# A change to a kernel

A Trainium2 kernel in raw Bass. Each change is traced through the code before it is run; then its result is given, and at the end why.

## The inputs

From the reference program:

~~~python
D_MODEL = 1024
BATCH = 1
SEQ = 256
DEPTH = 1
GRID_W = 64
CTX_LEN = 256
FNET_DIM = 512
FNET_GROUPS = 4
FNET_GROUP_DIM = FNET_DIM // FNET_GROUPS
HG_DIM = 512
HG_HEADS = 4
HG_HEAD_DIM = HG_DIM // HG_HEADS
HG_CHUNK = 16
D_FF = 2816
CONV_K = 3
N_MOD = 6
EPS = 1e-6
OFF_FNET = 0
OFF_Q = OFF_FNET + FNET_DIM
OFF_FF = OFF_Q + HG_DIM
OFF_FB = OFF_FF + HG_DIM
OFF_I = OFF_FB + HG_DIM
OFF_G = OFF_I + HG_DIM
OFF_GA = OFF_G + HG_DIM
OFF_GB = OFF_GA + D_MODEL
IN_DIM = OFF_GB + D_MODEL
N_MEM = 256
MIX_WIDTH = D_MODEL
POOL_WIDTH = MIX_WIDTH // 2
POOL_GROUPS = 4
POOL_GROUP_DIM = POOL_WIDTH // POOL_GROUPS
POOL_WINDOWS = (2, 4, 8, 16)
GLA_VALUE_WIDTH = MIX_WIDTH - POOL_WIDTH
GLA_KEY_WIDTH = GLA_VALUE_WIDTH // 2
GLA_HEADS = 4
GLA_DK = GLA_KEY_WIDTH // GLA_HEADS
GLA_DV = GLA_VALUE_WIDTH // GLA_HEADS
GLA_GATE_RANK = 16
GLA_GATE_NORMALIZER = 16.0
GLA_CHUNK = 64
OFF_Q_2 = POOL_WIDTH
OFF_K = OFF_Q_2 + GLA_KEY_WIDTH
OFF_V = OFF_K + GLA_KEY_WIDTH
def setup_inputs(seed=0):
    out = dict(first_inputs(seed))
    for name, value in second_inputs(seed + 1).items():
        if name != "x":
            out[name + "_2"] = value
    return out
def setup_inputs(seed=0):
    import zlib
    import numpy as np
    out = dict(_drawn_inputs(seed))
    spreads = {}
    factors = {'ctx': 3.802,
     'c_ctx': 3.253,
     'hg_lb': 8.0,
     'hg_onorm_g': 3.762,
     'ffn_conv_b': 7.614,
     'gk_b_2': 3.334,
     'gla_norm_w_2': 2.92,
     'norm_xattn_w_2': 8.0,
     'norm_mem_w_2': 6.968,
     'ffn_conv_b_2': 45.449,
     'norm_ffn_w_2': 8.0}
    for name, (base, spread) in spreads.items():
        noise = np.random.default_rng([zlib.crc32(name.encode()), seed]).standard_normal(out[name].shape)
        drawn = base * np.exp(spread * noise) if base else spread * noise
        out[name] = jnp.asarray(drawn.astype(out[name].dtype))
    for name, factor in factors.items():
        out[name] = (out[name] * factor).astype(out[name].dtype)
    return out
~~~

## The kernel

This version passes the check below. Parts that the changes do not touch are left out, as marked.

~~~python
import itertools
import numpy as np
import concourse.bass as bass
from concourse import mybir
from contextlib import ExitStack
F32 = mybir.dt.float32
F32R = mybir.dt.float32r
U8 = mybir.dt.uint8
ALU = mybir.AluOpType
ACT = mybir.ActivationFunctionType
AX = mybir.AxisListType.X
KT = 8
L = 256
# ... lines 14 to 30 left out
IN_Q, IN_FF, IN_G, IN_GA = 4, 8, 20, 24
# ... lines 32 to 44 left out
AHEAD = ("down", "w_out2", "wo")
# ... lines 46 to 65 left out
    def ffn(up, down, beside=()):
# ... lines 67 to 82 left out
    for kind, n in FILL:
# ... lines 84 to 118 left out
NCH = len(CHUNKS)
INDEX = {(name, n, k0): j for j, (name, n, k0, _) in enumerate(CHUNKS)}
def ch(name, n, k0=0):
    return INDEX[name, n, k0]
LAST_IN = ("w_in", IN_GA + 15)
def low_by():
    out = []
    for j, (name, n, _, _) in enumerate(CHUNKS):
        if name == "up" and n in (0, 1, NFF):
            out.append("dve")
        elif (name == "up2" and n in (0, 1, NFF)) or (name, n) == ("down2", NFF - 2):
            out.append("dve")
        elif name in ("up", "down", "up2", "down2") or (name == "wk" and n in (4, 5)) or (name == "wv" and n < 2):
            out.append("pool")
        elif (name, n) == ("w_in2", 16):
            out.append("pool")
        elif j <= ch("w_in", IN_Q + 3):
            out.append("dve")
        elif j <= ch(*LAST_IN):
            out.append("dve")
        elif name in ("w_a", "w_b") or (name == "w_out" and n == 0):
# ... lines 140 to 149 left out
    def up(self, event):
        assert self.order[self.n] == event, (event, self.order[self.n])
        self.n += 1
        return self.sem
# ... lines 154 to 156 left out
    def up(self):
        self.n += 1
        return self.sem
# ... lines 160 to 162 left out
    def wait_ge(self, signal, event):
        if signal is None:
            return
        value = event if isinstance(signal, Steps) else signal.at[event]
        if self.passed.get(id(signal), 0) < value:
            self.e.wait_ge(signal.sem, value)
            self.passed[id(signal)] = value
class Ring:
    def __init__(self, n):
        self.until, self.n, self.slot = [(None, None)] * n, 0, {}
    def take(self, key, signal, event):
        assert key not in self.slot, key
        i = self.n % len(self.until)
        self.n += 1
        free, self.until[i] = self.until[i], (signal, event)
        self.slot[key] = i
        return i, free
# ... lines 180 to 182 left out
def program(nc, D):
    with ExitStack() as ctx:
        M = {}
        def put(name, kb, shape, dt=F32):
            M[name] = nc.alloc_sbuf_tensor_at(name, shape, dt, offset=MEM0 + int(kb * 1024))
# ... lines 188 to 216 left out
        put("sq", 84, [128, 2, 512])
        put("ht", 88, [128, 2, 512])
        Z = 94
        put("maskf", Z + 100, [128, 1280])
        put("ada_sc", Z + 44, [128, 8, 8, 256])
        put("arow", Z + 108, [128, 2, 256])
# ... lines 223 to 230 stand in the diff
        put("kk", Z + 48, [128, 2, 2, 4, L])
        put("near", 88, [128, 4, L])
        put("T", Z + 56, [128, 2048])
        put("mh", Z + 48, [128, 8, L], F32R)
        put("ml", Z + 56, [128, 8, L], F32R)
        put("Q2", Z + 64, [128, 2, 4, L])
        put("qx", Z + 72, [128, 4, L])
        put("V", Z + 76, [128, 4, 512])
        put("gab", Z + 84, [128, 16, L])
# ... lines 240 to 244 left out
        put("Gs", Z + 100, [128, 4, L])
# ... lines 246 to 294 left out
        banks = [psum[:, i, :] for i in range(8)]
        def signal(name, events=(0,), step=1):
            return Signal(ctx.enter_context(nc.semaphore(f"s_{name}")), events, step)
        def landed(name, events=(0,)):
            return signal(f"l_{name}", events, 16)
        class S:
# ... lines 301 to 310 left out
            chunk = signal("chunk", range(NCH))
# ... lines 312 to 327 left out
            hi = signal("hi", range(NCH))
# ... lines 329 to 335 left out
            hch = signal("hch", range(KT))
# ... lines 337 to 343 left out
            gab = signal("gab", range(16))
            sqo = signal("sqo", ("h0", "h1", "g0", "g1"))
            fm = signal("fm", [("PP", g) for g in range(4)] + [("hi", g) for g in range(4)])
            ybh = signal("ybh", range(2))
            memx = signal("memx", [(v, k) for k in MEM_ORDER for v in ("sq", "scaled", "hi")])
# ... lines 349 to 356 left out
            xh = signal("xh", [(name, j) for name in AHEAD for j in range(8)])
# ... lines 358 to 378 left out
            hcl = signal("hcl", range(KT))
# ... lines 380 to 383 left out
            pick = signal("pick", SCAN)
            upd = signal("upd", range(7))
            Qf = signal("Qf")
            Gs = signal("Gs", range(4))
            on = signal("on", [(f, h) for f in range(2) for h in range(4)])
            yb = signal("yb", [(0, n) for n in range(2)] + [(1, h) for h in range(4)])
            fml = signal("fml", range(4))
# ... lines 391 to 396 stand in the diff
            sums = signal("sums", [(name, j) for name in RESIDUALS for j in range(1, 8)])
            hn = signal("hn", range(8))
            h2l = signal("h2l", range(8))
            taps = signal("taps", FTILES)
            glu = signal("glu", FPAIRS)
            gl = signal("gl", FPAIRS)
# ... lines 403 to 431 left out
        lin_ring, aux_ring = Ring(4), Ring(4)
        def col(name, i=0, n=1):
            return vec[:, VOFF[name] + i:VOFF[name] + i + n]
        def lin_bank(key):
            return banks[lin_ring.slot[key]]
# ... lines 437 to 441 left out
        def lo(j):
            return (S.lo_dve if LOW_BY[j] == "dve" else S.lo_pool), j
# ... lines 444 to 468 left out
        def up_bank(f, i):
            return banks[gate_bank[i]] if f else lin_bank((f, i))
# ... lines 471 to 482 left out
        def last_chunk(kind, n):
            if kind == "fnet":
                return ch("w_in_t", 2 * n + 1)
            return ch("w_in", (IN_G if kind == "g" else IN_GA) + n)
# ... lines 487 to 533 left out
        def pe(e):
            w = Engine(e)
            def weights(c):
                return tuple(x[:, c % HL, :].rearrange("p (k n) -> p k n", k=8) for x in (whi, wlo))
            def lin(name, n, ps, x, free=(None, None), beside=None, late=False):
                c = ch(name, n)
                wh, wl = weights(c)
                xh, xl, high, high_event, low, low_event = x
                w.wait_ge(*free)
                w.wait_ge(S.hi, c)
                for k in range(KTILES[name]):
                    w.wait_ge(high, high_event(k))
                    e.matmul(ps, wh[:, k, :], xh(k), start=k == 0, stop=False)
                    if not late:
                        w.wait_ge(*lo(c))
                        e.matmul(ps, wl[:, k, :], xh(k), start=False, stop=False)
                    w.wait_ge(low, low_event(k))
                    t = e.matmul(ps, wh[:, k, :], xl(k), start=False, stop=k == KTILES[name] - 1 and not late)
                    if beside and k == 2:
                        beside()
                if late:
                    w.wait_ge(*lo(c))
                    for k in range(KTILES[name]):
                        t = e.matmul(ps, wl[:, k, :], xh(k), start=False, stop=k == KTILES[name] - 1)
                t.then_inc(S.chunk.up(c))
            def lins(columns, x, lag):
                xh, xl, high, high_event, low, low_event = x
                cs = [ch(name, n) for name, n, _, _ in columns]
                for c, (_, _, _, free) in zip(cs, columns):
                    w.wait_ge(*free)
                    w.wait_ge(S.hi, c)
                for k in range(KT + lag):
# ... lines 566 to 572 left out
                    if k >= lag:
                        for c, (_, _, ps, _) in zip(cs, columns):
                            w.wait_ge(*lo(c))
                            t = e.matmul(ps, weights(c)[1][:, k - lag, :], xh(k - lag), start=False,
                                         stop=k - lag == KT - 1)
                            if k - lag == KT - 1:
                                t.then_inc(S.chunk.up(c))
            def lin_parts(columns, x, cut, between=None, one_bank=False):
                xh, xl, high, high_event, low, low_event = x
                for part in (range(cut), range(cut, KT)):
                    for name, n, ps, free in columns:
                        c = ch(name, n)
                        wh, wl = weights(c)
                        w.wait_ge(*free)
                        w.wait_ge(S.hi, c)
# ... lines 588 to 593 left out
                        w.wait_ge(*lo(c))
                        for k in part:
                            t = e.matmul(ps, wl[:, k, :], xh(k), start=False, stop=k == KT - 1, skip_group_check=one_bank)
                        if part[-1] == KT - 1:
                            t.then_inc(S.chunk.up(c))
                        elif between and name == columns[0][0] and n == columns[0][1]:
                            between()
            def lin_tok(name, n, outs, x, frees):
                xh, xl, high, high_event, low, low_event = x
                for half in range(2):
                    c = ch(name, 2 * n + half)
                    wh, wl = (v[:, c % HL, :].rearrange("p (k n) -> p k n", n=256) for v in (whi, wlo))
                    w.wait_ge(S.hi, c)
                    for m in range(2 * len(outs)):
# ... lines 608 to 611 left out
                        for k4 in range(4):
                            k = 4 * half + k4
                            w.wait_ge(high, high_event(k))
                            e.matmul(ps, xh(k)[:, sl], wh[:, k4, :], start=k == 0 and m % 2 == 0, stop=False,
                                     skip_group_check=True)
                            w.wait_ge(low, low_event(k))
                            e.matmul(ps, xl(k)[:, sl], wh[:, k4, :], start=False, stop=False, skip_group_check=True)
                        w.wait_ge(*lo(c))
                        for k4 in range(4):
                            k = 4 * half + k4
                            t = e.matmul(ps, xh(k)[:, sl], wl[:, k4, :], start=False, stop=k == KT - 1,
                                         skip_group_check=True)
                    t.then_inc(S.chunk.up(c))
            def lin_rows(name, chunks, last, outs, x, frees, ready):
                xh, xl, high, high_event, low, low_event = x
                for n in chunks:
                    c = ch(name, n)
                    wh, wl = (v[:, c % HL, :].rearrange("p (k n) -> p k n", n=512) for v in (whi, wlo))
                    w.wait_ge(S.hi, c)
                    for m, ps in enumerate(outs):
# ... lines 632 to 640 left out
                        w.wait_ge(*lo(c))
# ... lines 642 to 646 left out
                    t.then_inc(S.chunk.up(c))
# ... lines 648 to 664 left out
            hc_x = (lambda k: M["hch"][:, k, 0:L], lambda k: M["hcl"][:, k, 0:L],
                    S.hch, lambda k: k, S.hcl, lambda k: k)
            mn = (lambda k: M["mnh"][:, k, :], lambda k: M["mnl"][:, k, :],
                  S.memx, lambda k: ("hi", k), S.mnl, lambda k: k)
            def of(hi, lo, high, high_event, low, low_event):
                return (lambda k: M[hi][:, k, :], lambda k: M[lo][:, k, :], high, high_event, low, low_event)
            def ahead(name):
                return of("h2h", "h2l", S.xh, lambda k: (name, k), S.xl, lambda k: (name, k))
# ... lines 673 to 680 left out
            for half in range(2):
                t = e.matmul(banks[2 + half], one_row, M["crow"][:, half * 512:half * 512 + 512], start=True, stop=True)
                lin_ring.until[2 + half] = (S.rowc, "cb")
# ... lines 684 to 702 left out
            for j in range(TOGETHER):
                slot, free = lin_ring.take(("ff", j), S.sgf, j)
                columns.append((ch("w_in", IN_FF + j), banks[slot][:, :], free))
            xh, xl, high, high_event, low, low_event = hc_all
            def step(k, which, between=None, lag=2):
                for c, ps, free in (columns[j] for j in which):
                    if k == 0:
                        w.wait_ge(*free)
                        w.wait_ge(S.hi, c)
                    w.wait_ge(high, high_event(k))
                    e.matmul(ps, weights(c)[0][:, k, :], xh(k), start=k == 0, stop=False)
                if between:
                    between()
                for c, ps, _ in (columns[j] for j in which):
                    if k >= lag:
                        w.wait_ge(*lo(c))
                        e.matmul(ps, weights(c)[1][:, k - lag, :], xh(k - lag), start=False, stop=False)
                for c, ps, _ in (columns[j] for j in which):
                    w.wait_ge(low, low_event(k))
                    e.matmul(ps, weights(c)[0][:, k, :], xl(k), start=False, stop=False)
                if k == KT - 1:
                    for c, ps, _ in (columns[j] for j in which):
                        for k in range(KT - lag, KT):
                            t = e.matmul(ps, weights(c)[1][:, k, :], xh(k), start=False, stop=k == KT - 1)
                        t.then_inc(S.chunk.up(c))
# ... lines 728 to 731 left out
            for i in range(2):
                w.wait_ge(S.ssx, f"half{i}")
                for m in range(4):
                    t = e.matmul(banks[6][:, m:m + 1], M["sqs"][:, 4 * i, m * 128:m * 128 + 128], ones[:, 0:1],
                                 start=i == 0 and m == 0, stop=i == 1, skip_group_check=True)
# ... lines 737 to 769 left out
            for i in range(4):
                aux_ring.until[i] = (S.hcl, KT - 1)
            for j in range(TOGETHER, 8):
                slot, free = lin_ring.take(("ff", j), S.sgf, j)
                lin("w_in", IN_FF + j, banks[slot][:, :], hc_all, free, late=j < TOGETHER + 2)
            slots = [lin_ring.take(("V", m), S.V, m) for m in range(4)]
            lin_rows("w_in_t", range(4, 8), 7, [banks[s] for s, _ in slots], hc_all, [f for _, f in slots],
                     [("V", m) for m in range(3)])
            for h in range(4):
                slot, free = lin_ring.take(("q", h), S.qx, h)
                lin("w_in", IN_Q + h, banks[slot][:, 0:L], hc_x, free)
            fnet = []
            def filler(kind, n):
                if kind == "fnet":
                    if n == 0:
# ... lines 785 to 793 stand in the diff
                    slot, free = aux_ring.take(("kcT", d, s), S.kcT, 2 * d + s)
                    w.wait_ge(*free)
                    for h in range(4):
                        t = e.transpose(banks[4 + slot][:, h * 128:h * 128 + 128],
                                        M["kk"][:, 1, d, h, s * 128:s * 128 + 128], ident[:, :])
                    t.then_inc(S.keyT.up(2 * d + s))
            for kind, n in BESIDE[0]:
                filler(kind, n)
# ... lines 802 to 833 left out
            for v in range(7):
# ... lines 835 to 846 left out
                for i, (kind, n) in enumerate(BESIDE[v + 1]):
                    if v == 6 and i == 2:
                        halves()
                    filler(kind, n)
# ... lines 851 to 870 left out
            for g in range(4):
                slot, free = lin_ring.take(("tok", g), S.fm, ("PP", g))
# ... lines 873 to 879 left out
            for g in range(4):
                slot, free = lin_ring.take(("dim", g), S.fml, g)
# ... lines 882 to 887 left out
            fm = of("fmh", "fml", S.fm, lambda k: ("hi", k), S.fml, lambda k: k)
            yb = of("ybh", "ybl", S.ybh, lambda k: k // 2, S.ybl, lambda k: k // 2)
            merged = of("mh", "ml", S.mh, lambda k: k, S.ml, lambda k: k)
            for j in range(8):
                slot, free = lin_ring.take(("w_a", j), S.ga, j)
                lin("w_a", j, banks[slot][:, 0:L], fm, free)
                slot, free = lin_ring.take(("w_b", j), S.ml, j)
                lin("w_b", j, banks[slot][:, 0:L], yb, free)
            def residual(name, x, turns=0, cut=KT - 1, between=None):
                columns = []
                for j in range(turns):
                    slot, free = lin_ring.take((name, j), S.xnew, (name, j))
# ... lines 900 to 902 left out
                for j in range(turns, 8):
                    slot, free = lin_ring.take((name, j), S.xnew, (name, j))
                    lin(name, j, banks[slot][:, 0:L], x, free, late=j < 3)
            def mem_key(j, beside=None):
                slot, free = lin_ring.take(("wk", j), S.kT, j)
                lin("wk", j, banks[slot][:, 0:L], mn, free, beside)
# ... lines 909 to 926 left out
            def lin_wide(name, n, ps, free, beside=None):
                c = ch(name, n)
                wh, wl = weights(c)
                w.wait_ge(*free)
                w.wait_ge(S.hi, c)
                for k in range(KT):
                    w.wait_ge(S.xh, ("wo", k))
# ... lines 934 to 938 left out
                w.wait_ge(*lo(c))
                for k in range(KT):
                    t = e.matmul(ps[:, 0:L], wl[:, k, :], M["h2"][:, k, 0, :], start=False, stop=k == KT - 1,
                                 skip_group_check=True)
                t.then_inc(S.chunk.up(c))
# ... lines 944 to 957 left out
            def slab(f, down, k):
                c = ch(down, k)
                wh, wl = weights(c)
                gh, gl = M["gh"][:, k % GRING, :], M["gl"][:, k % GRING, :]
                w.wait_ge(S.hi, c)
                w.wait_ge(S.gh, (f, k))
                for j in range(8):
# ... lines 965 to 969 left out
                    w.wait_ge(*lo(c))
# ... lines 971 to 975 left out
                t.then_inc(S.chunk.up(c))
            def slabs(f, down, ks):
                for k in ks:
                    w.wait_ge(S.hi, ch(down, k))
                    w.wait_ge(S.gh, (f, k))
                for j in range(8):
                    ps = down_at(f, j)
                    for k in ks:
                        c = ch(down, k)
                        wh, wl = weights(c)
                        gh, gl = M["gh"][:, k % GRING, :], M["gl"][:, k % GRING, :]
                        e.matmul(ps, wh[:, j, :], gh, start=False, stop=False, skip_group_check=True)
                        w.wait_ge(*lo(c))
# ... lines 989 to 991 left out
                        if j == 7:
                            t.then_inc(S.chunk.up(c))
# ... lines 994 to 997 left out
            def slab_rows(ks):
                for k in ks:
                    w.wait_ge(S.hi, ch("down2", k))
                    w.wait_ge(S.gh, (1, k))
                for b in range(4):
# ... lines 1003 to 1011 left out
                    for k in ks:
                        c = ch("down2", k)
                        wh, wl = whi[:, c % HL, cols], wlo[:, c % HL, cols]
# ... lines 1015 to 1018 left out
                        w.wait_ge(*lo(c))
                        t = e.matmul(y_at(b), gh, wl, start=False, stop=k == NFF - 1, skip_group_check=True)
                        if b == 3:
                            t.then_inc(S.chunk.up(c))
# ... lines 1023 to 1170 left out
        def act(e):
            w = Engine(e)
            at = [0]
            def splits(upto):
                for j in range(at[0], min(upto, NCH)):
                    name, n, k0, k1 = CHUNKS[j]
                    w.wait_ge(S.w[j % RAW], j)
                    if j >= HL:
                        w.wait_ge(S.chunk, j - HL)
                    e.activation(whi[:, j % HL, 0:(k1 - k0) * 128], raw[:, j % RAW, 0:(k1 - k0) * 128],
                                 ACT.Copy).then_inc(S.hi.up(j))
# ... lines 1182 to 1184 left out
            def by_row(key, out, bank):
                w.wait_ge(S.spread, key)
                e.activation(out, bank, ACT.Copy).then_inc(S.by_row.up(key))
# ... lines 1188 to 1199 left out
            def mem_step(k):
# ... lines 1201 to 1210 left out
                e.activation(ht, memT[:, k, :], ACT.Copy,
                             scale=col("norm_mem_w_2", k)).then_inc(S.memx.up(("scaled", k)))
                w.wait_ge(S.memx, ("scaled", k))
                e.activation(M["mnh"][:, k, :], ht, ACT.Copy).then_inc(S.memx.up(("hi", k)))
            def mem_key(j):
                splits(ch("wk", j) + HL)
                w.wait_ge(S.chunk, ch("wk", j))
                w.wait_ge(S.ada, 47)
                e.activation(M["kT"][:, j, :], lin_bank(("wk", j))[:, 0:L], ACT.Copy).then_inc(S.kT.up(j))
            def mem_value(n):
                splits(ch("wv", 2 * n) + HL)
                splits(ch("wv", 2 * n + 1) + HL)
                w.wait_ge(S.chunk, ch("wv", 2 * n + 1))
                w.wait_ge(S.inv, "mem")
                for m in range(2):
                    e.activation(M["vM"][:, m, n * 256:n * 256 + 256], lin_bank(("wv", n))[:, m * 256:m * 256 + 256],
                                 ACT.Copy, scale=rc("mem")[:, m:m + 1]).then_inc(S.vM.up((n, m)))
# ... lines 1228 to 1248 left out
            e.activation(M["cb"][:, :], c_rows, ACT.Copy).then_inc(S.rowc.up("cb"))
# ... lines 1250 to 1252 left out
            def row(k):
# ... lines 1254 to 1256 left out
                e.activation(M["arow"][:, k % 2, :], mod_row(k), ACT.Copy).then_inc(S.arow.up(k))
            def operand(k):
                w.wait_ge(S.modk, k)
                w.wait_ge(S.xr, k)
                if k > 1:
                    w.wait_ge(S.hcl, k - 2)
# ... lines 1263 to 1266 left out
                e.activation(M["hch"][:, k, :], ht_bank(k), ACT.Copy).then_inc(S.hch.up(k))
# ... lines 1268 to 1279 left out
            for j in range(8):
                c = ch("w_in", IN_FF + j)
                splits(c + HL)
                w.wait_ge(S.chunk, c)
                w.wait_ge(*sq_free["ff", j])
                e.activation(sq_at(("ff", j)), lin_bank(("ff", j))[:, :], ACT.Sigmoid).then_inc(S.sgf.up(j))
# ... lines 1286 to 1288 left out
            for m in range(4):
                w.wait_ge(*((S.tokens, ("V", m)) if m < 3 else (S.chunk, ch("w_in_t", 7))))
                e.activation(M["V"][:, m, :], lin_bank(("V", m))[:, :], ACT.Copy).then_inc(S.V.up(m))
            for h in range(4):
                c = ch("w_in", IN_Q + h)
                splits(c + HL)
                w.wait_ge(S.chunk, c)
                w.wait_ge(*sq_free["q", h])
                e.activation(sq_at(("q", h))[:, 0:L], lin_bank(("q", h))[:, 0:L], ACT.Sigmoid).then_inc(S.sg.up(("q", h)))
            for d in range(2):
                for s in range(2):
                    w.wait_ge(S.keyT, 2 * d + s)
                    e.activation(M["kcT"][:, d, s, :, :], heads_of(aux_bank(("kcT", d, s))[:, :]),
                                 ACT.Copy).then_inc(S.kcT.up(2 * d + s))
            for d in range(2):
                w.wait_ge(S.state, d)
                e.activation(M["S0"][:, d, :, :], heads_of(aux_bank(("S0", d))[:, :]), ACT.Copy).then_inc(S.S0.up(d))
            def near(v):
                w.wait_ge(*((S.score, (v - 1, 1)) if v else (S.fk, ("k", 7))))
                if v:
                    w.wait_ge(S.upd, v - 1)
                for odd in range(2):
                    out, src = (x.rearrange("p h (n a c) -> p (h n) a c", a=2, c=1 << v)[:, :, odd, :]
                                for x in (M["near"], M["kk"][:, 0, odd, :, :]))
# ... lines 1313 to 1318 stand in the diff
                if kind == "fnet":
                    splits(c - 1 + HL)
                splits(c + HL)
                ps = lin_bank((kind, n))
                if kind == "fnet":
                    w.wait_ge(S.mask, 0)
                    for m in range(2 * n):
                        w.wait_ge(*((S.chunk, c) if m else (S.tokens, "fnet")))
                        e.activation(M["FN"][:, m, :], lin_bank(("fnet", m))[:, :], ACT.Copy).then_inc(S.FN.up(m))
                    continue
                w.wait_ge(S.chunk, c)
                if kind == "g":
# ... lines 1331 to 1339 stand in the diff
                    w.wait_ge(*sq_free["heads", f, n])
                    e.activation(sq_at(("heads", f, n)), aux_bank(("o", f, n))[:, :],
                                 ACT.Square).then_inc(S.sqo.up(names[n]))
                for n in range(2):
                    w.wait_ge(S.total, names[n])
                    root(names[n], aux_bank(names[n])[:, 0:4])
            def yb_high(n):
                w.wait_ge(S.yb, (0, n))
                e.activation(M["ybh"][:, 2 * n:2 * n + 2, :].rearrange("p a b -> p (a b)"), aux_bank(f"h{n}")[:, :],
                             ACT.Copy).then_inc(S.ybh.up(n))
# ... lines 1350 to 1352 left out
            for g in range(4):
                w.wait_ge(S.dft_mm, ("tok", g))
                e.activation(M["PP"][:, g, :], lin_bank(("tok", g))[:, :], ACT.Copy).then_inc(S.fm.up(("PP", g)))
                if g == 2:
                    yb_high(0)
                elif g == 3:
# ... lines 1359 to 1362 left out
            for g in range(4):
                w.wait_ge(S.dft_mm, ("dim", g))
                e.activation(M["fmh"][:, g, :], lin_bank(("dim", g))[:, 0:L], ACT.Copy).then_inc(S.fm.up(("hi", g)))
            mem_step(6)
            mem_step(7)
            for j in range(8):
# ... lines 1369 to 1371 left out
                e.activation(M["mh"][:, j, :], lin_bank(("w_b", j))[:, 0:L], ACT.Copy).then_inc(S.mh.up(j))
# ... lines 1373 to 1392 left out
            def residual(name):
                if name != "down":
                    splits(ch(name, 0) + HL)
                for j in range(8):
# ... lines 1397 to 1401 left out
                    if name in AHEAD:
                        if j == 0:
                            w.wait_ge(S.chunk, H2_READ[name])
                            w.wait_ge(S.const, "fgm")
                        w.wait_ge(S.xnew, (name, j))
                        e.activation(M["h2h"][:, j, :], xT[:, j, :], ACT.Copy,
                                     scale=gain_of(name)(j)).then_inc(S.xh.up((name, j)))
# ... lines 1409 to 1427 left out
            def cut(f, i):
                if i >= GRING:
                    w.wait_ge(S.chunk, ch("down2" if f else "down", i - GRING))
                w.wait_ge(S.glu, (f, i))
                e.activation(M["gh"][:, i % GRING, :], g_at(f, i), ACT.Copy).then_inc(S.gh.up((f, i)))
            def low_part(i, v):
                w.wait_ge(S.chunk, ch("up2", i + v * NFF))
                if i > 1:
                    w.wait_ge(S.value, i - 2)
                e.activation(M["sq"][:, i % 2, v * L:v * L + L], (value_bank[i] if v else up_bank(1, i))[:, L:2 * L],
                             ACT.Copy).then_inc(S.half.up((i, v)))
            def ffn(f, up, down):
                w.wait_ge(S.conv, 0)
                for i in range(NFF):
# ... lines 1442 to 1455 left out
                    else:
                        w.wait_ge(S.chunk, ch(up, i + NFF))
# ... lines 1458 to 1500 left out
            for m in range(2):
                w.wait_ge(*((S.chunk, ch("w_in2_t", 3)) if m else (S.tokens, "V2")))
                e.activation(M["V2"][:, m, :], lin_bank(("V2", m))[:, :], ACT.Copy,
                             scale=rc("rsd")[:, m:m + 1]).then_inc(S.V2.up(m))
            for h in range(4):
                if h == 3:
                    for g in range(4):
                        w.wait_ge(S.pooled, g)
                        e.activation(M["cth"][:, g, :], ht_at(("pooled", g)), ACT.Copy).then_inc(S.cth.up(g))
# ... lines 1510 to 1515 left out
            for h in range(4):
                w.wait_ge(S.yb, (1, h))
                e.activation(M["cth"][:, 4 + h, :], M[("zb", "az")[h // 2]][:, (h % 2) * L:(h % 2) * L + L],
                             ACT.Copy).then_inc(S.cth.up(4 + h))
# ... lines 1520 to 1523 left out
            def turn(h):
# ... lines 1525 to 1527 left out
                e.activation(M["PT"][:, h % 2, :], aux_bank(("turned", h))[:, :], ACT.Copy).then_inc(S.PT.up(h))
            def mix(h):
                w.wait_ge(S.att, ("mix", h))
                e.activation(M["oh"][:, 2 * h:2 * h + 2, :].rearrange("p a b -> p (a b)"), lin_bank(("mix", h))[:, :],
                             ACT.Copy).then_inc(S.oh.up(h))
# ... lines 1533 to 1564 left out
            for b in range(4):
                w.wait_ge(*((S.summed, (1, b)) if b < 3 else (S.chunk, ch("down2", NFF - 1))))
# ... lines 1567 to 1575 left out
        def dve(e):
# ... lines 1577 to 1579 left out
            def tt(out, a, b, op):
                return e.tensor_tensor(out, a, b, op)
# ... lines 1582 to 1584 left out
            def los(upto):
                for j in range(at[0], min(upto, NCH)):
                    if LOW_BY[j] == "dve":
                        w.wait_ge(S.hi, j)
# ... lines 1589 to 1602 left out
            def add_squares(name, j, n=L):
# ... lines 1604 to 1609 left out
                tt(acc, acc, sq_at((name, j))[:, 0:n], ALU.add).then_inc(S.sums.up((name, j)))
# ... lines 1611 to 1619 left out
            e.tensor_scalar(M["ab1"][:, :], col("ada_b", 8, 8), 1.0, None, ALU.add).then_inc(S.ab1.up(0))
# ... lines 1621 to 1623 left out
            def add(i, j, key):
                tt(M["sqs"][:, i, :], M["sqs"][:, i, :], M["sqs"][:, j, :], ALU.add).then_inc(S.ssx.up(key))
            for i in (0, 4):
                w.wait_ge(S.sqx, i + 1)
                add(i, i + 1, f"{i}{i + 1}")
                w.wait_ge(S.sqx, i + 3)
                add(i + 2, i + 3, f"{i + 2}{i + 3}")
                w.wait_ge(S.ssx, f"{i + 2}{i + 3}")
                add(i, i + 2, f"half{i // 4}")
            inverse("x")
            def modulation(k):
# ... lines 1635 to 1640 left out
                e.tensor_scalar(mod[:, k, :], t[:, 0, :], col("ada_b", k), None, ALU.add)
                e.tensor_scalar(amul[:, k, :], t[:, 1, :], M["ab1"][:, k:k + 1], col("norm1_g", k), ALU.add,
                                ALU.mult).then_inc(S.modk.up(k))
            def scaled(k):
                w.wait_ge(S.modk, k)
                w.wait_ge(S.xr, k)
                if k > 1:
                    w.wait_ge(S.hcl, k - 2)
                e.tensor_scalar(ht_bank(k)[:, 0:L], M["xr"][:, k, 0:L], amul[:, k, 0:1], mod[:, k, 0:1], ALU.mult,
                                ALU.add).then_inc(S.scaled.up(k))
            def operand_low(k):
                w.wait_ge(S.hch, k)
                tt(M["hcl"][:, k, :], ht_bank(k), M["hch"][:, k, :].bitcast(F32), ALU.subtract).then_inc(S.hcl.up(k))
# ... lines 1654 to 1686 left out
            tt(lbs[:, 0:4], lbs[:, 4:8], lbs[:, 8:12], ALU.add).then_inc(own())
# ... lines 1688 to 1692 left out
            e.tensor_scalar(lbs[:, 16:20], lbs[:, 12:16], -1.0, 1.0, ALU.mult, ALU.add).then_inc(S.lb.up("lb"))
            f, kk, qx, Q2 = M["f"], M["kk"], M["qx"], M["Q2"]
            w.wait_ge(S.hcl, 7)
            for j in range(8):
# ... lines 1697 to 1699 left out
                e.tensor_scalar(f[:, :, d, h, :], sq_at(("ff", j)).rearrange("p (w t) -> p w t", w=2),
                                lbs[:, 16 + h:17 + h], lbs[:, 12 + h:13 + h], ALU.mult,
                                ALU.add).then_inc(S.fk.up(("f", j)))
                w.wait_ge(S.fk, ("f", j))
                e.tensor_scalar(kk[:, :, d, h, :], f[:, :, d, h, :], -1.0, 1.0, ALU.mult,
                                ALU.add).then_inc(S.fk.up(("k", j)))
                los(ch("w_in", IN_FF + j) + HL + 1)
# ... lines 1707 to 1720 left out
            los(ch("w_in", IN_Q + 3) + 1)
            for _ in range(4):
                ada_step()
            for h in range(4):
                los(ch("w_in", IN_Q + h) + HL)
                w.wait_ge(S.sg, ("q", h))
                tt(qx[:, h, :], lin_bank(("q", h))[:, 0:L], sq_at(("q", h))[:, 0:L], ALU.mult).then_inc(S.qx.up(h))
            w.wait_ge(S.kc, 1)
            tt(M["ksum"][:, :, :], kk[:, 0, 0, :, :], kk[:, 0, 1, :, :], ALU.add).then_inc(S.scan_in.up("ksum"))
# ... lines 1730 to 1735 left out
            def pick(key, s, m):
                w.wait_ge(S.score, key)
                e.copy_predicated(A[:, s, :, s * 128:s * 128 + 128],
                                  mask[:, m * 128:m * 128 + 128].unsqueeze(1).broadcast_to((128, 4, 128)),
                                  heads_of(aux_bank(key)[:, :])).then_inc(S.pick.up(key))
            def gate_value(n):
# ... lines 1742 to 1747 stand in the diff
                pick(f"diag{s}", s, 7)
            def beside(fill):
                for kind, n in fill:
                    if kind == "fnet":
                        los(last_chunk(kind, n) - 1 + HL)
# ... lines 1753 to 1758 stand in the diff
                size = 1 << v
                for s in range(2):
                    w.wait_ge(S.pick, (v - 1, s) if v else f"diag{s}")
                    pick((v, s), s, v)
                T, T2, nb = tots(v), tots(v + 1), 4 * L // (2 * size)
                def blocks(x, odd):
# ... lines 1765 to 1789 left out
            def gated(i, h, squared, buf, gain, gate):
# ... lines 1791 to 1793 left out
                stt(buf[:, c], aux_bank(("o", i, h // 2))[:, c], gain, gate, ALU.mult, ALU.mult).then_inc(S.on.up((i, h)))
            def head(h):
                w.wait_ge(S.Gs, h)
                gated(0, h, f"h{h // 2}", M["hr"][:, h // 2, :], col("hg_onorm_g", h), M["Gs"][:, h, :])
# ... lines 1798 to 1818 left out
            for g in range(4):
                w.wait_ge(S.fm, ("hi", g))
                tt(M["fml"][:, g, :], lin_bank(("dim", g))[:, 0:L], M["fmh"][:, g, :].bitcast(F32),
                   ALU.subtract).then_inc(S.fml.up(g))
            def merged_low(j):
                w.wait_ge(S.mh, j)
                tt(M["ml"][:, j, :], lin_bank(("w_b", j))[:, 0:L], M["mh"][:, j, :].bitcast(F32),
                   ALU.subtract).then_inc(S.ml.up(j))
            for j in range(8):
                ga, gb, ps = M["gab"][:, j, :], M["gab"][:, 8 + j, :], lin_bank(("w_b", j))[:, 0:L]
                w.wait_ge(S.chunk, ch("w_a", j))
                w.wait_ge(S.gab, j)
                tt(ga, lin_bank(("w_a", j))[:, 0:L], ga, ALU.mult).then_inc(S.ga.up(j))
                if j:
                    merged_low(j - 1)
                w.wait_ge(S.chunk, ch("w_b", j))
                w.wait_ge(S.gab, 8 + j)
# ... lines 1836 to 1838 left out
                tt(ps, ps, ga, ALU.add).then_inc(S.merged.up(j))
# ... lines 1840 to 1843 left out
            for j in range(8):
                los(ch("w_out", j) + HL)
                w.wait_ge(S.chunk, ch("w_out", j))
                stt(xT[:, j, :], lin_bank(("w_out", j))[:, 0:L], mod[:, 16 + j, 0:1], xT[:, j, :], ALU.mult,
                    ALU.add).then_inc(S.xnew.up(("w_out", j)))
# ... lines 1849 to 1852 left out
            stt(amul[:, :, 0], mod[:, 32:40, 0], 1.0, col("norm2_g", 0, 8), ALU.add, ALU.mult).then_inc(S.mod.up("amul2"))
# ... lines 1854 to 1857 left out
            def h2_low(k):
                w.wait_ge(S.h2h, k)
                stt(M["h2l"][:, k, :], ht_at(("hn", k)), mod[:, 24 + k, 0:1], M["h2h"][:, k, :].bitcast(F32), ALU.add,
# ... lines 1861 to 1880 left out
            def ffn(f, up):
                others = TAPS1 if f else TAPS2
                for i in range(NFF):
                    tiles = [(i, 2 * i), (i + NFF, 2 * i + 1)]
                    if f:
# ... lines 1886 to 1889 left out
                        tt(both[:, L:2 * L], value[:, 0:L], M["sq"][:, i % 2, L:2 * L], ALU.add).then_inc(S.value.up(i))
# ... lines 1891 to 1914 left out
            def residual(name):
                def low(j):
                    w.wait_ge(S.xh, (name, j))
# ... lines 1918 to 1923 left out
                for j in range(8):
                    if name == "down":
                        ps = down_at(0, j)
                        w.wait_ge(*((S.summed, (0, j | 1)) if j < 6 else (S.chunk, ch(name, NFF - 1))))
                    else:
# ... lines 1929 to 1931 left out
                        w.wait_ge(S.chunk, ch(name, j))
# ... lines 1933 to 1965 left out
            stt(rc("rsd"), rc("rs1"), EPS, ps[:, 2:4], ALU.mult, ALU.add).then_inc(S.both.up(0))
# ... lines 1967 to 1969 left out
            def raw2(n, out, ps, rows=128):
                los(ch("w_in2", n) + HL)
                w.wait_ge(S.chunk, ch("w_in2", n))
# ... lines 1973 to 1991 left out
            e.tensor_tensor_scan(cs2[:, :], M["rm"][:, :, :].rearrange("p a b -> p (a b)"), lg[:, :], 0.0, ALU.mult,
                                 ALU.add).then_inc(S.logg.up("sum"))
# ... lines 1994 to 2015 left out
            tt(s2[:, :, 1:272], pp[:, :, 1:272], pp[:, :, 0:271], ALU.add).then_inc(own())
            w.wait_ge(own_dve, own_dve.n)
            tt(s4[:, :, 3:272], s2[:, 1:4, 3:272], s2[:, 1:4, 1:270], ALU.add).then_inc(own())
            w.wait_ge(own_dve, own_dve.n)
            los(ch("w_in2_t", 1) + HL)
            tt(s8[:, :, 7:272], s4[:, 1:3, 7:272], s4[:, 1:3, 3:268], ALU.add).then_inc(own())
            w.wait_ge(own_dve, own_dve.n)
            tt(s16[:, :, 15:272], s8[:, 1:2, 15:272], s8[:, 1:2, 7:264], ALU.add).then_inc(own())
# ... lines 2024 to 2096 left out
            def low_mix(h):
                w.wait_ge(S.oh, h)
                oh, ol = (x[:, 2 * h:2 * h + 2, :].rearrange("p a b -> p (a b)") for x in (M["oh"], M["ol"]))
                tt(ol, lin_bank(("mix", h))[:, :], oh.bitcast(F32), ALU.subtract).then_inc(S.ol.up(h))
            for h in range(4):
                for n in (2 * h, 2 * h + 1):
                    los(ch("wq", n) + HL)
                    w.wait_ge(S.chunk, ch("wq", n))
                    tt(M["qT"][:, n, :], lin_bank(("wq", n))[:, 0:L], M["rsd1"][:, :], ALU.mult).then_inc(S.qT.up(n))
# ... lines 2106 to 2129 left out
            for m in range(2):
                part = M["ysum"][:, 2 * m:2 * m + 1]
                w.wait_ge(S.ysq, 2 * m)
                e.tensor_scalar(part, part, 1.0 / 1024, EPS, ALU.mult, ALU.add).then_inc(S.ys.up(m))
# ... lines 2134 to 2140 left out
        def pool(e):
            w = Engine(e)
            at = [0]
            def los(upto):
                for j in range(at[0], min(upto, NCH)):
                    if LOW_BY[j] == "pool":
                        w.wait_ge(S.hi, j)
# ... lines 2148 to 2155 left out
            def mem_low(k):
                if k != MEM_ORDER[0]:
# ... lines 2158 to 2162 left out
                    e.tensor_tensor(acc, acc, sq_at(("memsq", k))[:, 0:L], ALU.add).then_inc(S.summ.up(k))
                w.wait_ge(S.memx, ("hi", k))
# ... lines 2165 to 2173 left out
            w.wait_ge(S.xh, ("down", 7))
# ... lines 2175 to 2180 left out
        def sync(e):
            w = Engine(e)
            at = [0]
            def loads(upto):
                for j in range(at[0], min(upto, NCH)):
                    name, n, k0, k1 = CHUNKS[j]
                    if j >= RAW:
                        w.wait_ge(*lo(j - RAW))
# ... lines 2189 to 2252 left out
            w.wait_ge(S.xh, ("down", 7))
# ... lines 2254 to 2355 left out
~~~

## The check

Each version is built for the chip and then run in the instruction-level simulator with its race detector on. The run must end, and the outputs must be finite and agree with the reference within bounds. A version can fail by a data race, a semaphore race, a deadlock, NaN or inf, wrong values, a read of memory that it has not written, or a refusal by the build. The simulator fills memory that was never written with NaN and refuses most reads of bytes that still belong to an earlier tile.

## Change 1, to the kernel above

~~~diff
--- before.py
+++ after.py
@@ -223,8 +223,8 @@
         put("cs", Z + 110, [128, 8, 32])
         put("hr", Z + 32, [128, 2, 512])
         put("xg", Z, [128, 8, L])
-        put("hch", Z, [128, 8, 512], F32R)
-        put("hcl", Z + 16, [128, 8, 512], F32R)
+        put("hc2", Z, [128, 2, 8, 512], F32R)
+        M["hch"], M["hcl"] = M["hc2"][:, 0, :, :], M["hc2"][:, 1, :, :]
         put("memT", Z + 36, [128, 8, L])
         put("f", Z + 32, [128, 2, 2, 4, L])
         put("A", Z + 40, [128, 2, 4, L])
@@ -391,6 +391,8 @@
             ga = signal("ga", range(8))
             ybl = signal("ybl", range(2))
             gb = signal("gb", range(8))
+            gsum = signal("gsum", range(16))
+            gpart = signal("gpart", range(16))
             merged = signal("merged", range(8))
             ml = signal("ml", range(8))
             xnew = signal("xnew", [(name, j) for name in RESIDUALS for j in range(8)])
@@ -785,9 +787,25 @@
                         fnet.extend(lin_ring.take((kind, m), S.FN, m) for m in range(2))
                     lin_rows("w_in_t", (2 * n, 2 * n + 1), 3, [banks[s] for s, _ in fnet], hc_x, [f for _, f in fnet],
                              ["fnet"])
+                elif kind == "g":
+                    slot, free = lin_ring.take((kind, n), S.Gs, n)
+                    lin("w_in", IN_G + n, banks[slot][:, 0:L], hc_x, free)
                 else:
-                    slot, free = lin_ring.take((kind, n), *{"g": (S.Gs, n), "gate": (S.gab, n)}[kind])
-                    lin("w_in", (IN_G if kind == "g" else IN_GA) + n, banks[slot][:, 0:L], hc_x, free)
+                    slot, free = lin_ring.take((kind, n), S.gsum, n)
+                    gate_wide(n, banks[slot], free)
+            def gate_wide(n, ps, free):
+                c = ch("w_in", IN_GA + n)
+                wh, wl = weights(c)
+                w.wait_ge(*free)
+                w.wait_ge(S.hi, c)
+                for k in range(KT):
+                    e.matmul(ps.rearrange("p (v t) -> p v t", v=2), wh[:, k, :], M["hc2"][:, :, k, 0:L], start=k == 0,
+                             stop=False, skip_group_check=True)
+                w.wait_ge(*lo(c))
+                for k in range(KT):
+                    t = e.matmul(ps[:, 0:L], wl[:, k, :], xh(k)[:, 0:L], start=False, stop=k == KT - 1,
+                                 skip_group_check=True)
+                t.then_inc(S.chunk.up(c))
             w.wait_ge(S.kc, 1)
             for d in range(2):
                 for s in range(2):
@@ -1313,6 +1331,9 @@
                     t = e.activation(out, src, ACT.Copy)
                 t.then_inc(S.near.up(v))
             near(0)
+            def gate(n):
+                w.wait_ge(S.gsum, n)
+                e.activation(M["gab"][:, n, :], M["gab"][:, n, :], ACT.Sigmoid).then_inc(S.gab.up(n))
             second = {fill[1]: v for v, fill in enumerate(BESIDE) if 0 < v < 7}
             for kind, n in FILL:
                 c = last_chunk(kind, n)
@@ -1331,9 +1352,13 @@
                     e.activation(M["Gs"][:, n, :], ps[:, 0:L], ACT.Sigmoid).then_inc(S.sg.up(("g", n)))
                 else:
                     w.wait_ge(S.score, "diag1")
-                    e.activation(M["gab"][:, n, :], ps[:, 0:L], ACT.Sigmoid).then_inc(S.gab.up(n))
+                    e.activation(M["gab"][:, n, :], ps[:, L:2 * L], ACT.Copy).then_inc(S.gpart.up(n))
                 if (kind, n) in second:
                     near(second[kind, n])
+                if kind == "gate" and n >= 3:
+                    gate(n - 3)
+            for n in range(13, 16):
+                gate(n)
             def heads(f, names):
                 for n in range(2):
                     w.wait_ge(S.heads, (f, n))
@@ -1742,6 +1767,10 @@
                 ps, g = lin_bank(("g", n)), M["Gs"][:, n, :]
                 w.wait_ge(S.sg, ("g", n))
                 tt(g, ps[:, 0:L], g, ALU.mult).then_inc(S.Gs.up(n))
+            def gate_sum(n):
+                ps = lin_bank(("gate", n))
+                w.wait_ge(S.gpart, n)
+                tt(M["gab"][:, n, :], ps[:, 0:L], M["gab"][:, n, :], ALU.add).then_inc(S.gsum.up(n))
             w.wait_ge(S.scan_in, "A1")
             w.wait_ge(S.mask, 0)
             for s in range(2):
@@ -1753,6 +1782,8 @@
                     los(last_chunk(kind, n) + HL)
                     if kind == "g":
                         gate_value(n)
+                    if kind == "gate":
+                        gate_sum(n)
                 ada_step()
             beside(BESIDE[0])
             for v in range(7):
~~~

### Trace

1. Hunks in order.
   - Memory map: `hch` and `hcl` become the two halves of one F32R buffer `hc2` at Z.
   - Signals: `gsum` and `gpart`, 16 events each, step 1.
   - PE: "g" keeps `lin`. "gate" takes a `lin_ring` slot freed by `gsum` and runs `gate_wide`, 512 columns in one bank.
   - ACT: `gate(n)` is an in-place sigmoid on `gab`. The fill loop copies `ps[:, L:2L]` into `gab`, and `gate` trails by three.
   - DVE: `gate_sum(n)` adds `ps[:, 0:L]` to `gab` and is called in `beside`.

2. Layout. `hc2` is 2*8*512*4 = 32768 bytes per partition. Half 0 starts at Z and half 1 at Z + 16384 bytes, which is Z+16 KiB. These are the old addresses, and the end is still Z+32, where `f` and `hr` begin. `M["hch"]` is now a view of shape [128, 8, 512]. The printed uses (`[:, k, :]`, `[:, k, 0:L]`, `.bitcast(F32)` on a slice) all slice it first, so they stay valid. No space changes.

3. Operands of `gate_wide`. The moving operand `M["hc2"][:, :, k, 0:L]` has partitions from dim 0, then step 4096 count 2, then step 1 count 256. That is 512 columns, and 4096 fits the 16-bit step. The output is `ps` seen as [128, 2, 256], 2048 bytes, exactly one bank. The Trainium skill allows one bank and 512 moving columns per matmul. The stationary `wh[:, k, :]` is as in `lin`. All are legal.

4. Arithmetic and written bits. At k=0 `start` clears the bank's bits and overwrites all 512 columns. For k=1..7 both halves accumulate: columns 0:256 hold wh*xh, and 256:512 hold wh*xl. The second loop adds wl*xh into 0:256 with `start=False`; the bits there are set, so it adds. `stop` never covers columns 256:512. Does that matter? `last_mm` has no observable effect in hardware, and `skip_group_check=True` is passed. The sum of the halves is wh*xh + wl*xh + wh*xl, the three terms of `lin`. Values agree up to rounding order.

5. Which `xh` does `gate_wide` use? It has no parameter of that name, so it closes over the one in `pe`, bound by `xh, xl, high, ... = hc_all`. It is indexed `xh(k)[:, 0:L]`, which fits an operand wider than L. The definition stands after `filler` but before `for kind, n in BESIDE[0]`, so the name exists at the first call.

6. The waits on `S.hch` and `S.hcl` are gone from the gate path. Is the read ordered? Earlier in the PE stream, `lin("w_in", IN_FF + j, ..., hc_all, ...)` and the q columns waited for both signals at every k up to 7. Those waits precede every filler in the same stream, so all written halves are covered. The `S.hi, c` and `lo(c)` waits remain. The weight slot is released by `t.then_inc(S.chunk.up(c))` on the last matmul, and matmuls complete in order.

7. Bank sharing, first gate n=0. PE increments `chunk`. ACT waits `S.chunk, c` and `diag1`, reads columns 256:512, writes `gab[0]` and increments `gpart`. DVE waits `gpart` 0 before touching the bank, so the ACT and DVE reads of one bank cannot overlap. DVE has no direct chunk wait, but `gpart` follows from it. PE reuses the slot after `gsum` 0, which follows both reads. No PSUM conflict remains.

8. `gab[n]` passes from the ACT copy to the DVE add (after `gpart` n), then to the ACT sigmoid (`w.wait_ge(S.gsum, n)`). Its later user waits `S.gab, j` or `8 + j`. Each handover has its own wait. `ada_sc` spans Z+44 to Z+108 and overlaps `gab` at Z+84 to Z+100, but the first writer of `gab` is still ACT, after the same `diag1` wait.

9. Event order. n=3 issues gate(0), n=9 issues gate(6), n=15 issues gate(12), then 13, 14 and 15 follow. That is sixteen ascending events, as `gab` declares. `gpart` and `gsum` rise once per gate in fill order. The fill order itself is left out, but the earlier `S.gab.up(n)` in that order satisfied the assertion for range(16), so it is ascending. Each semaphore has one incrementing engine.

10. Operand legality on DVE and ACT. `gate_sum` takes one PSUM and one SBUF input and writes fp32 to SBUF in place. The ACT copy reads PSUM and writes SBUF. Both are allowed.

11. Can ACT at gate(n-3) block DVE? Suppose gate n-3 lies in group v'. DVE reaches it after the picks of level v'-1, which need the scores of v'-1 and thus `near(v'-1)`. ACT issues that after item 1 of group v'-1, earlier than any item of group v'. `splits` and `gpart` for that item are issued too. DVE can therefore arrive.

12. Can DVE in `gate_sum(n)` block PE? Chunk c_n needs its low part, produced by an earlier `los` call in the DVE stream, and a ring slot at least four takes back. Those slots are released by earlier DVE sums or by `Gs`. In a middle group, item 2 needs ACT past `near(v)`, which waits `upd` v-1. The place of `upd` relative to `beside` is left out. `los` already needs `hi` from the same ACT iteration, which suggests `upd` comes first.

13. Group 0: the DVE picks of diag0 and diag1 precede `beside(BESIDE[0])`. Previously slot release by a gate also needed `diag1` through ACT, so no new dependence on the diagonal scores arises.

14. Last group: PE runs `halves()` before item 2 of BESIDE[7]. If `halves` needed a DVE result issued after `beside(BESIDE[7])`, the new wait of DVE on chunk c_n for item 2 would close a cycle. The body of `halves` and the DVE lines after the picks are left out. No printed line shows such a need, but this is the largest open point. The final gate(13..15) waits need only `gpart` values already issued by ACT.

15. Weighing. Data, bank and event order close on printed lines. Two more semaphores against the 256 on the core, of which some are reserved, cannot be counted. The riskiest new access is the DVE read of the gate bank beside ACT's read, closed by `w.wait_ge(S.gpart, n)`, with `gsum` guarding reuse. The residual risk is a cycle around `halves`. The version is expected to pass.

Verdict before the run: it passes the check (chance of passing: 77 in 100).

### Result

The version passed the check. It also gave the right result on a Trainium2 chip.

## Why change 1 passed

A near version read memory that it had not written, or went out of bounds:

~~~text
RuntimeError: Attempt to read data for sbuf tensor hc2_87 (id: 44) accessed memory that's potentially conflicting with
  - hch_85 (line 187, 
~~~

From that version to this one:

~~~diff
--- before.py
+++ after.py
@@ -224,7 +224,6 @@
         put("hr", Z + 32, [128, 2, 512])
         put("xg", Z, [128, 8, L])
-        put("hch", Z, [128, 8, 512], F32R)
-        put("hcl", Z + 16, [128, 8, 512], F32R)
         put("hc2", Z, [128, 2, 8, 512], F32R)
+        M["hch"], M["hcl"] = M["hc2"][:, 0, :, :], M["hc2"][:, 1, :, :]
         put("memT", Z + 36, [128, 8, L])
         put("f", Z + 32, [128, 2, 2, 4, L])
~~~

The easiest place to break was the new operand `M["hc2"][:, :, k, 0:L]`: the bytes it reads are written elsewhere as `M["hch"][:, k, :]` and `M["hcl"][:, k, :]`. The line that keeps it right is `M["hch"], M["hcl"] = M["hc2"][:, 0, :, :], M["hc2"][:, 1, :, :]`. Writers and reader then share one allocation.

The near version instead made three `put` allocations: `hch` at Z, `hcl` at Z + 16 and `hc2` at Z. The addresses match: each half is 8·512·4 = 16384 bytes. Yet its run refused a read of "sbuf tensor hc2_87" as conflicting with "hch_85". The message does not name the instruction; it is likely the first matmul of `gate_wide`, the only printed reader of `hc2`. The deciding rule comes from the message and the check's description: the simulator refuses most reads under one allocation of bytes written under another. Whether the near version would work on a chip was not run.

The rest also holds. The PE stream waited on every `S.hch` and `S.hcl` event in the earlier `hc_all` columns. The operand has 2·256 = 512 columns, one 2 KiB bank. `w.wait_ge(S.gpart, n)` orders the DVE read after ACT's, and `S.gsum` guards reuse of the bank.

The trace in hindsight. Step 2 decided it, noting that `M["hch"]` "is now a view", but it closed on addresses and slicing and never asked under which allocation the bytes are owned; step 15 then named another access as riskiest.

Step 14 is false in "need only `gpart` values already issued by ACT": `gate` waits on `S.gsum`, which also needs DVE to reach `gate_sum`. Step 11's `near(v'-1)` "after item 1 of group v'-1" fails for v' = 1, since `near(0)` stands before the loop; its conclusion survives.

Steps 12 and 14 rested on left-out lines about `upd` and `halves`, and step 9 inferred the fill order. The pass settles those doubts for this build, and the chip gave the right result.

To carry over. When a change reads two existing buffers through one wider operand, check that the old names are views of the new allocation and not separate allocations at equal offsets, besides checking waits and addresses.
